# A change to a kernel

A Trainium2 kernel in Tile for eight cores. Each change is traced through the code before it is run; then its result is given, and at the end why.

## The inputs

From the reference program:

~~~python
D_MODEL = 1024
BATCH = 1
SEQ = 2048
DEPTH = 1
D_MIX = 2 * D_MODEL
D_MLSTM = D_MIX // 2
N_MLSTM_HEADS = 4
DV_HEAD = D_MLSTM // N_MLSTM_HEADS
DQK_HEAD = DV_HEAD // 2
D_QK = N_MLSTM_HEADS * DQK_HEAD
D_CONV = D_MIX - D_MLSTM
N_CONV_GROUPS = 16
CONV_WIDTH = 3
CHUNK = 64
EPS = 1e-6
SPLIT_SIZES = (D_QK, D_QK, D_MLSTM, D_MLSTM, D_MLSTM, N_MLSTM_HEADS, N_MLSTM_HEADS,
               D_CONV, D_CONV, D_CONV, D_CONV)
IN_COLS = 2 * D_QK + 3 * D_MLSTM + 2 * N_MLSTM_HEADS + 4 * D_CONV
kernel_name = "hymba_mlstm_shortconv_hybrid"
_drawn_inputs = setup_float32
def setup_float32(seed: int = 0) -> dict:
    key = jax.random.key(0)
    ks = jax.random.split(key, 11)
    x = jax.random.normal(ks[0], (BATCH, SEQ, D_MODEL), jnp.float32)
    norm_pre = 1.0 + 0.02 * jax.random.normal(ks[1], (DEPTH, D_MODEL), jnp.float32)
    norm_post = 1.0 + 0.02 * jax.random.normal(ks[2], (DEPTH, D_MODEL), jnp.float32)
    w_in = jax.random.normal(ks[3], (DEPTH, D_MODEL, IN_COLS), jnp.float32) * (D_MODEL ** -0.5)
    b_igate = 0.1 * jax.random.normal(ks[4], (DEPTH, N_MLSTM_HEADS), jnp.float32)
    b_fgate = (jnp.linspace(3.0, 6.0, N_MLSTM_HEADS, dtype=jnp.float32)[None, :]
               + 0.1 * jax.random.normal(ks[5], (DEPTH, N_MLSTM_HEADS), jnp.float32))
    head_norm = 1.0 + 0.02 * jax.random.normal(ks[6], (DEPTH, D_MLSTM), jnp.float32)
    conv_w = jax.random.normal(ks[7], (DEPTH, CONV_WIDTH, D_CONV), jnp.float32) * (CONV_WIDTH ** -0.5)
    conv_norm = 1.0 + 0.02 * jax.random.normal(ks[8], (DEPTH, D_CONV), jnp.float32)
    w_out = jax.random.normal(ks[9], (DEPTH, D_MIX, D_MODEL), jnp.float32) * (D_MIX ** -0.5)
    return {"x": x, "norm_pre": norm_pre, "norm_post": norm_post, "w_in": w_in,
            "b_igate": b_igate, "b_fgate": b_fgate, "head_norm": head_norm,
            "conv_w": conv_w, "conv_norm": conv_norm, "w_out": w_out}
def setup_float32(seed=0):
    import zlib
    import numpy as np
    out = dict(_drawn_inputs(seed))
    spreads = {}
    factors = {'norm_post': 11.309, 'b_igate': 64.0, 'head_norm': 34.611, 'conv_norm': 21.082}
    for name, (base, spread) in spreads.items():
        noise = np.random.default_rng([zlib.crc32(name.encode()), seed]).standard_normal(out[name].shape)
        drawn = base * np.exp(spread * noise) if base else spread * noise
        out[name] = __import__('jax').numpy.asarray(drawn.astype(out[name].dtype))
    for name, factor in factors.items():
        out[name] = (out[name] * factor).astype(out[name].dtype)
    return out
def setup_inputs():
    return {k: jnp.asarray(v).astype(jnp.bfloat16) for k, v in setup_float32(0).items()}
~~~

## The kernel

This version passes the check below.

~~~python
from contextlib import ExitStack
import concourse.bass as bass
import concourse.tile as tile
from concourse import mybir
from concourse.libnrt import PhysicalAddress, logical_to_physical_core_id
from concourse.replica_groups import get_dma_mask_from_physical
AF = mybir.ActivationFunctionType
OP = mybir.AluOpType
BF = mybir.dt.bfloat16
F32 = mybir.dt.float32
GROUPS = [list(range(8))]
P = 128
D = 1024
KT = 8
NS = 8
EPS = 1e-6
NEG = -1.0e30
SLOT = 264
def input_shard_spec():
    return {}
def kernel(tc, ins, outs):
    nc = tc.nc
    x, w_in, w_out = ins["x"][0], ins["w_in"][0], ins["w_out"][0]
    out = outs[0][0]
    nc.scalar.preload_act_table_set("natural_log_exp_and_others")
    sp_pid = nc.sync.partition_id()
    dve_pid = nc.vector.partition_id()
    with (
        tc.sbuf_pool(name="cst", bufs=1) as cst,
        tc.sbuf_pool(name="wts", bufs=1) as wts,
        tc.sbuf_pool(name="acts", bufs=1) as acts,
        tc.sbuf_pool(name="work", bufs=2) as work,
        tc.sbuf_pool(name="small", bufs=1) as small,
        tc.psum_pool(name="pp", bufs=3) as pp,
        tc.psum_pool(name="ps", bufs=2) as ps,
        tc.psum_pool(name="pq", bufs=3) as pq,
    ):
        region = ExitStack()
        region.enter_context(tc.manual_schedule(engines={
            mybir.EngineType.PE, mybir.EngineType.Activation, mybir.EngineType.DVE, mybir.EngineType.Pool}))
        row0 = (sp_pid % 2) * 1024
        x_sb = acts.tile([P, NS, D], BF, name="x_sb", tag="big0")
        w_vkg = acts.tile([P, KT, 392], BF, name="w_vkg", tag="recv")
        def wsrc(col, n):
            return w_in[:, bass.ds(col, n)].rearrange("(k p) c -> p k c", p=P)
        sh = sp_pid // 2
        dh = dve_pid // 2
        vecp = small.tile([8, P], BF, name="vecp")
        nc.scalar.dma_start(out=vecp[:], in_=ins["norm_pre"][0].rearrange("(k p) -> k p", p=P))
        nc.scalar.dma_start(out=w_vkg[:, :, 384:392], in_=wsrc(4096, 8))
        act_pid = nc.scalar.partition_id()
        nc.sync.dma_start(out=x_sb[:, 0, :], in_=x[bass.ds(row0, P), :])
        nc.sync.dma_start(out=x_sb[:, 1, :], in_=x[bass.ds(row0 + P, P), :])
        nc.sync.dma_start(out=w_vkg[:, :, 0:256], in_=wsrc(1024 + sh * 256, 256))
        nc.sync.dma_start(out=x_sb[:, 2, :], in_=x[bass.ds(row0 + 2 * P, P), :])
        nc.sync.dma_start(out=w_vkg[:, :, 256:384], in_=wsrc(512 + sh * 128, 128))
        nc.sync.dma_start(out=x_sb[:, 3, :], in_=x[bass.ds(row0 + 3 * P, P), :])
        for i in range(4, NS, 2):
            nc.sync.dma_start(
                out=x_sb[:, i:i + 2, :],
                in_=x[bass.ds(row0 + i * P, 2 * P), :].rearrange("(n p) d -> p n d", p=P),
            )
        vecs = small.tile([10, P], BF, name="vecs")
        gb_bias = small.tile([P, 2, 4], BF, name="gb_bias")
        nc.sync.dma_start(out=gb_bias[:, 0, :], in_=ins["b_igate"][0:1, :].partition_broadcast(P))
        nc.sync.dma_start(out=gb_bias[:, 1, :], in_=ins["b_fgate"][0:1, :].partition_broadcast(P))
        w_u = wts.tile([P, KT, 256], BF, name="w_u")
        w_gc = wts.tile([P, KT, 256], BF, name="w_gc")
        w_gb = wts.tile([P, KT, 256], BF, name="w_gb")
        w_zc = wts.tile([P, KT, 256], BF, name="w_zc")
        w_q = wts.tile([P, KT, 128], BF, name="w_q")
        w_o = wts.tile([P, KT, 256], BF, name="w_o")
        w_z = wts.tile([P, KT, 256], BF, name="w_z")
        for t, col, n in ((w_u, 4104, 256), (w_gc, 6152, 256), (w_gb, 5128, 256), (w_q, 0, 128), (w_zc, 7176, 256),
                          (w_z, 3072, 256), (w_o, 2048, 256)):
            nc.sync.dma_start(out=t[:], in_=wsrc(col + sh * n, n))
            if t is w_gc:
                nc.sync.dma_start(out=vecs[0:2, :], in_=ins["head_norm"][0, bass.ds(sh * 256, 256)].rearrange("(k p) -> k p", p=P))
                nc.sync.dma_start(out=vecs[2:4, :], in_=ins["conv_norm"][0, bass.ds(sh * 256, 256)].rearrange("(k p) -> k p", p=P))
                for j in range(3):
                    nc.sync.dma_start(out=vecs[4 + 2 * j:6 + 2 * j, :], in_=ins["conv_w"][0, j, bass.ds(sh * 256, 256)].rearrange("(k p) -> k p", p=P))
        wo = wts.tile([P, 16, D], BF, name="wo")
        for i in (2, 3, 0, 1):
            nc.sync.dma_start(
                out=wo[:, 4 * i:4 * i + 4, :],
                in_=w_out[512 * i:512 * i + 512, :].rearrange("(k p) c -> p k c", p=P),
            )
        gpost = cst.tile([P, 512], BF, name="gpost")
        xres = cst.tile([P, 2, 2, 512], BF, name="xres")
        for c in range(2):
            cs = slice(c * 512, c * 512 + 512)
            nc.sync.dma_start(out=gpost[c * 64:c * 64 + 64, :], in_=ins["norm_post"][0:1, cs].partition_broadcast(64))
            for g in range(2):
                for h in range(2):
                    nc.sync.dma_start(out=xres[c * 64:c * 64 + 64, g, h, :],
                                      in_=x[bass.ds(h * 1024 + g * 512 + sp_pid * 64, 64), cs])
        wz = work.tile([P, 512], BF, name="wz", tag="h2", bufs=8)
        nc.vector.memset(wz[:], 0.0)
        ident = cst.tile([P, P], BF, name="ident")
        identf = cst.tile([P, P], F32, name="identf")
        epst = cst.tile([P, 1], F32, name="epst")
        nc.gpsimd.memset(epst[:], EPS)
        nhalf = cst.tile([P, 1], F32, name="nhalf")
        nc.gpsimd.memset(identf[:], 1.0)
        nc.gpsimd.affine_select(out=identf[:], in_=identf[:], pattern=[[-1, P]], compare_op=OP.is_equal,
                                fill=0.0, base=0, channel_multiplier=1)
        nc.gpsimd.memset(nhalf[:], -0.5)
        nc.vector.tensor_copy(ident[:], identf[:])
        flags = small.tile([P, 2], F32, name="flags")
        nc.gpsimd.memset(flags[:, 0:1], 0.0)
        nc.gpsimd.memset(flags[:, 1:2], 1.0)
        later = small.tile([P, 1], F32, name="later")
        nc.vector.tensor_copy(later[:], flags[:, bass.ds(dve_pid % 2, 1)])
        g_pre = small.tile([P, 8], F32, name="g_pre")
        xT = acts.tile([P, KT, NS * P], BF, name="xT", tag="big1")
        k_sb = acts.tile([P, NS, P], BF, name="k_sb")
        kT = acts.tile([P, NS, P], BF, name="kT")
        v1 = acts.tile([P, NS, 257], BF, name="v1")
        graw = small.tile([P, NS, 8], F32, name="graw")
        ssx = small.tile([P, NS], F32, name="ssx")
        rsx = small.tile([P, NS], F32, name="rsx")
        ssb = small.tile([P, 2], F32, name="ssb")
        xn_l = {}
        def stats(i):
            junk = work.tile([P, D], BF, name="junk", tag="junk", bufs=1)
            c = 640 if i < 2 else D
            if i < 2:
                jv = work.tile([P, 512], BF, name="jv", tag="h2", bufs=8)
                nc.vector.scalar_tensor_tensor(jv[:, 0:D - c], x_sb[:, i, c:], 1.0 / D, x_sb[:, i, c:], op0=OP.mult,
                                               op1=OP.mult, accum_out=ssb[:, i:i + 1])
                nc.vector.tensor_scalar(ssb[:, i:i + 1], ssb[:, i:i + 1], EPS, None, op0=OP.add)
            nc.scalar.activation(junk[:, 0:c], x_sb[:, i, 0:c], AF.Square, scale=float(D) ** -0.5, accum_out=ssx[:, i:i + 1])
            nc.scalar.activation(rsx[:, i:i + 1], ssx[:, i:i + 1], AF.Ln, bias=ssb[:, i:i + 1] if i < 2 else epst[:])
            nc.scalar.activation(rsx[:, i:i + 1], rsx[:, i:i + 1], AF.Exp, scale=-0.5)
        def scale(i):
            xn = work.tile([P, D], BF, name="xn", tag="xn")
            nc.vector.tensor_scalar(xn[:], x_sb[:, i, :], rsx[:, i:i + 1], None, op0=OP.mult)
            xn_l[i] = xn
        px_l, pvk_l, pk_l = {}, {}, {}
        def tr(i):
            px_l[i] = ps.tile([P, KT, P], BF, name="px", tag="ps")
            for k in range(KT):
                nc.tensor.transpose(px_l[i][:, k, :], xn_l[i][:, k * P:(k + 1) * P], ident[:])
        def evac(i, h=None):
            js = slice(0, KT) if h is None else slice(4 * h, 4 * h + 4)
            nc.vector.tensor_tensor(
                xT[:, js, i * P:(i + 1) * P], px_l[i][:, js, :],
                g_pre[:, js].unsqueeze(2).to_broadcast([P, KT if h is None else 4, P]), op=OP.mult)
        def vproj(i, h):
            if not h:
                pvk_l[i] = pq.tile([P, 392], F32, name="pvk", tag="pq")
            for k in range(4 * h, 4 * h + 4):
                nc.tensor.matmul(pvk_l[i][:, 0:256], xT[:, k, i * P:(i + 1) * P], w_vkg[:, k, 0:256],
                                 start=(k == 0), stop=(k == KT - 1))
        def v_out(i):
            nc.scalar.activation(v1[:, i, 0:256], pvk_l[i][:, 0:256], AF.Copy)
        def kproj(i):
            pk_l[i] = pq.tile([P, 136], F32, name="pkg", tag="pq")
            for k in range(KT):
                nc.tensor.matmul(pk_l[i][:], xT[:, k, i * P:(i + 1) * P], w_vkg[:, k, 256:392],
                                 start=(k == 0), stop=(k == KT - 1))
        def k_out(i):
            nc.scalar.activation(k_sb[:, i, :], pk_l[i][:, 0:P], AF.Copy)
            nc.vector.tensor_copy(graw[:, i, :], pk_l[i][:, P:P + 8])
        def vkg(i):
            pvk = pvk_l[i] = pq.tile([P, 392], F32, name="pvk", tag="pq")
            for k in range(KT):
                nc.tensor.matmul(pvk[:], xT[:, k, i * P:(i + 1) * P], w_vkg[:, k, :],
                                 start=(k == 0), stop=(k == KT - 1))
        def kg_out(i):
            pvk = pvk_l[i]
            nc.scalar.activation(v1[:, i, 0:256], pvk[:, 0:256], AF.Copy)
            nc.scalar.activation(k_sb[:, i, :], pvk[:, 256:384], AF.Copy)
            nc.vector.tensor_copy(graw[:, i, :], pvk[:, 384:392])
        def kt(h):
            pk = pq.tile([P, 4, P], BF, name="pk", tag="pq")
            for j in range(4):
                nc.tensor.transpose(pk[:, j, :], k_sb[:, h * 4 + j, :], ident[:])
            nc.scalar.activation(kT[:, h * 4:h * 4 + 4, :], pk[:], AF.Copy)
        warm = pq.tile([P, 512], F32, name="warm", tag="pq")
        def warm_up(n):
            for _ in range(n):
                nc.tensor.matmul(warm[:], wz[:, 0:P], wz[:], start=True, stop=True)
        stats(0)
        warm_up(8)
        pvp = pq.tile([P, 8], BF, name="pvp", tag="pq")
        nc.tensor.transpose(pvp[:], vecp[:], ident[0:8, 0:8])
        nc.vector.tensor_copy(g_pre[:], pvp[:])
        warm_up(6)
        stats(1)
        scale(0)
        tr(0)
        scale(1)
        evac(0, 0)
        tr(1)
        stats(2)
        vproj(0, 0)
        evac(0, 1)
        vproj(0, 1)
        evac(1, 0)
        kproj(0)
        evac(1, 1)
        vproj(1, 0)
        vproj(1, 1)
        scale(2)
        tr(2)
        stats(3)
        evac(2, 0)
        scale(3)
        evac(2, 1)
        v_out(0)
        v_out(1)
        k_out(0)
        kproj(1)
        stats(4)
        for i in range(3, NS):
            tr(i)
            if i + 1 < NS:
                scale(i + 1)
            evac(i)
            if i + 2 < NS:
                stats(i + 2)
            vkg(i - 1)
            if i == 3:
                k_out(1)
            else:
                kg_out(i - 2)
        vkg(NS - 1)
        kg_out(NS - 2)
        kg_out(NS - 1)
        triu = cst.tile([P, P], F32, name="triu")
        nc.gpsimd.memset(triu[:], 1.0)
        nc.gpsimd.affine_select(out=triu[:], in_=triu[:], pattern=[[1, P]], compare_op=OP.is_ge,
                                fill=0.0, base=0, channel_multiplier=-1)
        ones1 = cst.tile([1, P], F32, name="ones1")
        nc.gpsimd.memset(ones1[:], 1.0)
        zero8 = cst.tile([NS, P], F32, name="zero8")
        nc.gpsimd.memset(zero8[:], 0.0)
        nc.gpsimd.memset(v1[:, :, 256:257], 1.0)
        send = acts.tile([P, SLOT], F32, name="send")
        nc.gpsimd.memset(send[:, 262:264], 0.0)
        pt = [acts.tile([P, 1026], BF, name=f"pt{t}") for t in range(2)]
        for t in range(2):
            nc.gpsimd.memset(pt[t][:, 0:2], 0.0)
        blk = cst.tile([P, P], BF, name="blk")
        nc.gpsimd.memset(blk[:], 0.0)
        nc.gpsimd.memset(blk[0:64, 0:64], 1.0 / 64)
        nc.gpsimd.memset(blk[64:128, 64:128], 1.0 / 64)
        sel = cst.tile([P, NS, P], BF, name="sel")
        wsp = cst.tile([P, 2, P], BF, name="wsp")
        nc.gpsimd.memset(wsp[:], 0.0)
        nc.gpsimd.memset(sel[:], 0.0)
        for q in range(3):
            nc.gpsimd.tensor_copy(sel[32 * q:32 * q + NS, :, :],
                                  identf[0:NS, 0:NS].unsqueeze(2).to_broadcast([NS, NS, P]))
        pair = cst.tile([P, 64], F32, name="pair")
        nc.gpsimd.tensor_tensor(pair[:], identf[:, 0:64], identf[:, 64:128], op=OP.add)
        mneg = cst.tile([P, P], BF, name="mneg")
        nc.gpsimd.memset(mneg[:], 0.0)
        nc.gpsimd.affine_select(out=mneg[:], in_=mneg[:], pattern=[[1, P]], compare_op=OP.is_ge,
                                fill=NEG, base=0, channel_multiplier=-1)
        yc = acts.tile([P, 2, 2, 512], BF, name="yc")
        rc = acts.tile([P, 2, 2, 8, 64], BF, name="rc")
        ym = acts.tile([P, 2, 2, 512], BF, name="ym")
        rm = [acts.tile([P, 2, 8, 64], BF, name=f"rm{g}") for g in range(2)]
        recv = acts.tile([P, 8, SLOT], F32, name="recv", tag="recv")
        fin = [acts.tile([P, 2, 8, 512], BF, name="fin0"), acts.tile([P, 2, 8, 512], BF, name="fin1", tag="big0")]
        cuts = [[(0, 512)], [(0, 512)], [(0, 256), (256, 512)], [(0, 256), (256, 512)]]
        nsem = [4, 5, 6, 8, 10]
        def gather(cc, u):
            g, h = u // 2, u % 2
            for arm in tc.SwitchCoreId([mybir.EngineType.Pool], n=256):
                rank = arm.logical % 8
                base = arm.logical - rank
                cores = [logical_to_physical_core_id(base + r, arm.node_id_4) for r in range(8)]
                assert cores[rank] == arm.pa.phys
                to = PhysicalAddress.from_phys(cores[0], node_id=arm.node_id_4)
                for b, cut in enumerate(cuts[u]):
                    cols = slice(*cut)
                    if rank:
                        cc.remote_dma(fin[g][:, h, rank, cols], fin[g][:, h, 0, cols], remote_sem=cc.sems[nsem[u] + b],
                                      pid=to.pnc, routing_id=to.rid,
                                      dma_engine_mask=get_dma_mask_from_physical(cores[rank], cores[0]))
                    else:
                        n = sum(get_dma_mask_from_physical(cores[r], cores[0]).bit_count() for r in range(1, 8))
                        cc.wait_inc(cc.sems[nsem[u] + b], n, acquire=[fin[g][:, h, 1:8, cols]])
            r0 = h * 1024 + g * 512
            own = 1 if u == 3 else 0
            jobs = [(0, 1, 0, 512)] * own + [(own, 8, lo, hi) for lo, hi in cuts[u]]
            for j0, j1, lo, hi in jobs:
                for c in range(2):
                    q, cond = ((nc.sync, sp_pid == 0), (nc.scalar, act_pid == 0))[max(c, j1 == 1) * (u == 3)]
                    q.dma_start(out=out[r0 + j0 * 64:r0 + j1 * 64, c * 512 + lo:c * 512 + hi].rearrange("(j r) d -> r j d", r=64),
                                in_=fin[g][c * 64:c * 64 + 64, h, j0:j1, lo:hi], cond=cond)
        with tc.collective(replica_groups=GROUPS, sems=nsem[4], shared_outs=[
                recv[:], rc[:], rm[0][:], rm[1][:], fin[0][:], fin[1][:]]) as cc:
            def group(wt, t, b, acc=None):
                acc = pp.tile([P, 512], F32, name="acc", tag="pp")
                for k in range(KT):
                    nc.tensor.matmul(acc[:], wt[:, k, t * P:(t + 1) * P],
                                     xT[:, k, b * 512:(b + 1) * 512], start=(k == 0), stop=(k == KT - 1))
                return acc
            def hb(b):
                return slice(b * 512, b * 512 + 512)
            li = small.tile([P, NS], F32, name="li")
            zf = small.tile([P, NS], F32, name="zf")
            bi = small.tile([P, 2], F32, name="bi")
            az = small.tile([P, NS], F32, name="az")
            lf = small.tile([P, NS], F32, name="lf")
            lib = small.tile([P, NS], F32, name="lib")
            g8 = small.tile([NS, 2, P], F32, name="g8")
            b8 = small.tile([NS, P], F32, name="b8")
            mu8 = small.tile([NS, P], F32, name="mu8")
            brow = small.tile([1, 2, NS], F32, name="brow")
            m1 = small.tile([1, NS], F32, name="m1")
            fcs = small.tile([1, NS], F32, name="fcs")
            row1 = small.tile([1, NS + 1], F32, name="row1")
            tot = small.tile([1, 1], F32, name="tot")
            w1 = small.tile([P, NS], F32, name="w1")
            kw1 = acts.tile([P, NS, P], BF, name="kw1", tag="kw")
            def gates0():
                nc.vector.tensor_copy(bi[:], gb_bias[:, :, bass.ds(dh, 1)].rearrange("p a b -> p (a b)"))
                nc.vector.tensor_scalar(li[:], graw[:, :, bass.ds(dh, 1)].rearrange("p a b -> p (a b)"), bi[:, 0:1], None, op0=OP.add)
                nc.vector.tensor_scalar(zf[:], graw[:, :, bass.ds(dh + 4, 1)].rearrange("p a b -> p (a b)"), bi[:, 1:2], None, op0=OP.add)
                nc.scalar.activation(az[:], zf[:], AF.Abs)
                nc.scalar.activation(az[:], az[:], AF.Exp, scale=-1.0)
                nc.scalar.activation(az[:], az[:], AF.Ln, bias=1.0)
                nc.vector.scalar_tensor_tensor(lf[:], zf[:], 0.0, az[:], op0=OP.min, op1=OP.subtract)
            def gates1():
                pb = pq.tile([P, NS], F32, name="pb", tag="pq")
                nc.tensor.matmul(pb[:], triu[:], lf[:], start=True, stop=True)
                pr = pq.tile([NS, 2, P], F32, name="pr", tag="pq")
                nc.tensor.matmul(pr[:, 0, :], li[:], identf[:], start=True, stop=True)
                nc.tensor.matmul(pr[:, 1, :], lf[:], identf[:], start=True, stop=True)
                nc.vector.tensor_copy(g8[:], pr[:])
                nc.vector.tensor_tensor_scan(b8[:], g8[:, 1, :], zero8[:], 0.0, op0=OP.add, op1=OP.add)
                nc.vector.tensor_tensor_scan(mu8[:], g8[:, 1, :], g8[:, 0, :], NEG, op0=OP.add, op1=OP.max)
                nc.vector.tensor_sub(lib[:], li[:], pb[:])
            def gates2():
                prow = pq.tile([1, 2, NS], F32, name="prow", tag="pq")
                nc.tensor.matmul(prow[:, 0, :], b8[:, P - 1:P], identf[0:NS, 0:NS], start=True, stop=True)
                nc.tensor.matmul(prow[:, 1, :], mu8[:, P - 1:P], identf[0:NS, 0:NS], start=True, stop=True)
                nc.vector.tensor_copy(brow[:], prow[:])
                nc.vector.tensor_tensor_scan(m1[:], brow[:, 0, :], brow[:, 1, :], 0.0, op0=OP.add, op1=OP.max)
                nc.vector.tensor_tensor_scan(fcs[:], brow[:, 0, :], zero8[0:1, 0:NS], 0.0, op0=OP.add, op1=OP.add)
                nc.vector.tensor_sub(tot[:], fcs[:, NS - 1:NS], m1[:, NS - 1:NS])
                nc.vector.tensor_sub(row1[:, 0:NS], brow[:, 0, :], fcs[:])
                nc.vector.tensor_scalar(row1[:, 0:NS], row1[:, 0:NS], tot[:], None, op0=OP.add)
                nc.vector.tensor_copy(row1[:, NS:NS + 1], m1[:, NS - 1:NS])
            def gates3():
                pb1 = pq.tile([P, NS + 1], F32, name="pb1", tag="pq")
                nc.tensor.matmul(pb1[:], ones1[:], row1[:], start=True, stop=True)
                nc.vector.tensor_add(w1[:], lib[:], pb1[:, 0:NS])
                nc.vector.tensor_copy(send[:, 257:258], pb1[:, NS:NS + 1])
                nc.scalar.activation(w1[:], w1[:], AF.Exp)
            def gates4():
                for c in range(NS):
                    nc.vector.tensor_scalar(kw1[:, c, :], k_sb[:, c, :], w1[:, c:c + 1], None, op0=OP.mult)
            def handoff():
                pC = pq.tile([P, 257], F32, name="pC", tag="pq")
                for c in range(NS):
                    nc.tensor.matmul(pC[:], kw1[:, c, :], v1[:, c, :], start=(c == 0), stop=(c == NS - 1))
                nc.vector.tensor_copy(send[:, 0:257], pC[:])
                inc = cc.remote_dma_broadcast_einops(recv[:], send[:], remote_sem=cc.sems[0], repeat="R p f -> S p R f")
                cc.wait_inc(cc.sems[0], inc, acquire=[recv[:]])
            vec = small.tile([P, 10], F32, name="vec")
            g_head = small.tile([P, 2], F32, name="g_head")
            g_conv = small.tile([P, 2], F32, name="g_conv")
            def vectors():
                pv = pq.tile([P, 10], BF, name="pv", tag="pq")
                nc.tensor.transpose(pv[:], vecs[:], ident[0:10, 0:10])
                nc.vector.tensor_copy(vec[:], pv[:])
                nc.vector.tensor_scalar(g_head[:], vec[:, 0:2], 4.0, None, op0=OP.mult)
                nc.vector.tensor_scalar(g_conv[:], vec[:, 2:4], 0.5, None, op0=OP.mult)
            u_l, cv_l, y_l, rst_l = {}, {}, {}, {}
            def u_evac(acc, t, b):
                u = work.tile([P, 512], BF, name="u_sb", tag="h2", bufs=8)
                nc.scalar.activation(u[:], acc[:], AF.Copy)
                u_l[t, b] = u
            def gc_evac(acc, t, b):
                nc.vector.tensor_tensor(pt[t][:, 2 + b * 512:514 + b * 512], acc[:], u_l[t, b][:], op=OP.mult)
                if b == 1:
                    nc.vector.tensor_copy(send[:, 258 + 2 * t:260 + 2 * t], pt[t][:, 1024:1026])
            def conv(t, b):
                if t not in cv_l:
                    cv_l[t] = work.tile([P, 1024], BF, name="cv", tag="xn")
                cv = cv_l[t]
                lo, hi = (0, 514) if b == 0 else (514, 1024)
                c1 = work.tile([P, 514], BF, name="c1", tag="junk", bufs=1)
                cc1 = c1[:, 0:hi - lo]
                nc.vector.tensor_scalar(cv[:, lo:hi], pt[t][:, lo:hi], vec[:, 4 + t:5 + t], None, op0=OP.mult)
                nc.vector.tensor_scalar(cc1, pt[t][:, lo + 1:hi + 1], vec[:, 6 + t:7 + t], None, op0=OP.mult)
                nc.vector.tensor_add(cv[:, lo:hi], cv[:, lo:hi], cc1)
                nc.vector.tensor_scalar(cc1, pt[t][:, lo + 2:hi + 2], vec[:, 8 + t:9 + t], None, op0=OP.mult)
                nc.vector.tensor_add(cv[:, lo:hi], cv[:, lo:hi], cc1)
            def halo(t):
                cv = cv_l[t]
                nc.vector.scalar_tensor_tensor(cv[:, 0:2], ho[:, 258 + 2 * t:260 + 2 * t], vec[:, 4 + t:5 + t], cv[:, 0:2],
                                               op0=OP.mult, op1=OP.add)
                nc.vector.scalar_tensor_tensor(cv[:, 0:1], ho[:, 259 + 2 * t:260 + 2 * t], vec[:, 6 + t:7 + t], cv[:, 0:1],
                                               op0=OP.mult, op1=OP.add)
            y = [acts.tile([P, 1024], BF, name=f"y{t}") for t in range(2)]
            sq_l = {}
            def gb_evac(acc, t, b):
                nc.vector.tensor_tensor(y[t][:, hb(b)], acc[:], cv_l[t][:, hb(b)], op=OP.mult)
                sq = work.tile([P, 512], BF, name="sq", tag="h2", bufs=8)
                nc.gpsimd.tensor_tensor(sq[:], y[t][:, hb(b)], y[t][:, hb(b)], op=OP.mult)
                sq_l[t, b] = sq
            def gnorm(t, b):
                pm = ps.tile([P, 512], F32, name="pm", tag="ps")
                nc.tensor.matmul(pm[:], blk[:], sq_l[t, b][:], start=True, stop=True)
                lg = work.tile([P, 512], F32, name="lg", tag="lg", bufs=2)
                nc.scalar.activation(lg[:], pm[:], AF.Ln, bias=epst[:])
                rst = work.tile([P, 512], BF, name="rst", tag="h2", bufs=8)
                nc.scalar.activation(rst[:], lg[:], AF.Exp, scale=-0.5)
                rst_l[t, b] = rst
            def yscale(t, b):
                nc.vector.tensor_tensor(y[t][:, hb(b)], y[t][:, hb(b)], rst_l[t, b][:], op=OP.mult)
            th_l = {}
            def tanh(key, acc):
                th = work.tile([P, 512], BF, name="th", tag="h2", bufs=8)
                nc.scalar.activation(th[:], acc[:], AF.Tanh, scale=0.5)
                th_l[key] = (th, acc)
            def yc_out(t, b):
                th, acc = th_l["zc", t, b]
                nc.vector.scalar_tensor_tensor(th[:], th[:], 1.0, acc[:], op0=OP.add, op1=OP.mult)
                nc.vector.scalar_tensor_tensor(yc[:, t, b], y[t][:, hb(b)], g_conv[:, t:t + 1], th[:], op0=OP.mult, op1=OP.mult)
            def yc_send():
                inc = cc.remote_dma_broadcast_einops(rc[:].rearrange("p i g R f -> p (i g) (R f)"),
                                                     yc[:].rearrange("p i g f -> p (i g) f"), remote_sem=cc.sems[1],
                                                     rearrange="R p i (S f) -> S p i (R f)")
                cc.wait_inc(cc.sems[1], inc, acquire=[rc[:]])
            qT = acts.tile([P, 1024], BF, name="qT")
            ho = acts.tile([P, SLOT], F32, name="ho")
            m2 = small.tile([1, NS + 1], F32, name="m2")
            mprev8 = small.tile([NS, 1], F32, name="mprev8")
            m8 = small.tile([NS, P], F32, name="m8")
            wi8 = small.tile([NS, 2, P], F32, name="wi8")
            wr1 = small.tile([NS, 2, P], F32, name="wr1")
            wmid = small.tile([NS, 2, P], BF, name="wmid")
            row2 = small.tile([1, 2, NS], F32, name="row2")
            cb = acts.tile([P, NS, 257], BF, name="cb")
            kw2 = acts.tile([P, NS, P], BF, name="kw2", tag="kw")
            w2d = small.tile([P, 2, NS], F32, name="w2d")
            em = small.tile([P, NS], F32, name="em")
            st_l = [ho]
            def prelude0():
                nc.vector.tensor_scalar(ho[:], recv[:, bass.ds((dve_pid + 7) % 8, 1), :].rearrange("p a f -> p (a f)"),
                                        later[:], None, op0=OP.mult)
                nc.vector.tensor_copy(m2[:, 0:1], ho[0:1, 257:258])
                nc.vector.tensor_tensor_scan(m2[:, 1:NS + 1], brow[:, 0, :], brow[:, 1, :], ho[0:1, 257:258], op0=OP.add, op1=OP.max)
                nc.gpsimd.tensor_copy(cb[:, 0, :], ho[:, 0:257])
            def prelude1():
                pmc = pq.tile([NS, 1], F32, name="pmc", tag="pq")
                nc.tensor.matmul(pmc[:], m2[:, 0:NS], ones1[:, 0:1], start=True, stop=True)
                nc.vector.tensor_copy(mprev8[:], pmc[:])
                nc.vector.scalar_tensor_tensor(m8[:], b8[:], mprev8[:], mu8[:], op0=OP.add, op1=OP.max)
                nc.vector.tensor_sub(row2[:, 0, :], brow[:, 0, :], m2[:, 1:NS + 1])
                nc.vector.tensor_add(row2[:, 1, :], row2[:, 0, :], m2[:, 0:NS])
                nc.vector.tensor_sub(wi8[:, 0, :], b8[:], m8[:])
                nc.vector.tensor_scalar(wi8[:, 1, :], wi8[:, 0, :], mprev8[:], None, op0=OP.add)
            def prelude2():
                pem = pq.tile([P, NS], F32, name="pem", tag="pq")
                nc.tensor.matmul(pem[:], m8[:], identf[0:NS, 0:NS], start=True, stop=True)
                pb2 = pq.tile([P, 2, NS], F32, name="pb2", tag="pq")
                nc.tensor.matmul(pb2[:], ones1[:], row2[:], start=True, stop=True)
                nc.vector.tensor_add(w2d[:, 0, :], lib[:], pb2[:, 0, :])
                nc.vector.tensor_copy(w2d[:, 1, :], pb2[:, 1, :])
                nc.scalar.activation(em[:], pem[:], AF.Exp, scale=-1.0)
                nc.scalar.activation(w2d[:], w2d[:], AF.Exp)
                nc.vector.tensor_copy(wsp[0:NS], wi8[:])
                nc.vector.tensor_sub(wr1[:], wi8[:], wsp[0:NS])
                nc.vector.tensor_copy(wsp[32:32 + NS], wr1[:])
                nc.vector.tensor_copy(wmid[:], wr1[:])
                nc.vector.tensor_sub(wsp[64:64 + NS], wr1[:], wmid[:])
            def keys2():
                for c in range(NS - 1):
                    nc.gpsimd.tensor_scalar(kw2[:, c, :], k_sb[:, c, :], w2d[:, 0, c:c + 1], None, op0=OP.mult)
            def state(c):
                pU = pq.tile([P, 257], F32, name="pU", tag="pq")
                nc.tensor.matmul(pU[:], kw2[:, c, :], v1[:, c, :], start=True, stop=True)
                nst = work.tile([P, 257], F32, name="nst", tag="nst")
                nc.vector.scalar_tensor_tensor(nst[:], st_l[-1][:, 0:257], w2d[:, 1, c:c + 1], pU[:], op0=OP.mult, op1=OP.add)
                nc.gpsimd.tensor_copy(cb[:, c + 1, :], nst[:])
                st_l.append(nst)
            ie = acts.tile([P, NS, P], BF, name="ie")
            ed = acts.tile([P, NS, P], BF, name="ed")
            qs = acts.tile([P, NS, P], BF, name="qs")
            def wrows(c2):
                pw = ps.tile([P, 2, 2, P], F32, name="pw", tag="ps")
                for j in range(2):
                    nc.tensor.matmul(pw[:, 0, j, :], sel[0:72, c2 + j, :], wsp[0:72, 0, :], start=True, stop=False)
                    nc.tensor.matmul(pw[:, 0, j, :], ident[:], mneg[:], start=False, stop=True)
                    nc.tensor.matmul(pw[:, 1, j, :], sel[0:72, c2 + j, :], wsp[0:72, 1, :], start=True, stop=True)
                nc.scalar.activation(ie[:, c2:c2 + 2, :], pw[:, 1, :, :], AF.Exp)
                for j in range(2):
                    nc.scalar.activation(ed[:, c2 + j, :], pw[:, 0, j, :], AF.Exp, bias=lib[:, c2 + j:c2 + j + 1])
            def q_evac(acc, b):
                nc.scalar.activation(qT[:, hb(b)], acc[:], AF.Copy, scale=float(P) ** -0.5)
            def q_scale(b):
                nc.vector.tensor_tensor(qs[:, 4 * b:4 * b + 4, :], qT[:, hb(b)].rearrange("p (c t) -> p c t", c=4),
                                        ie[:, 4 * b:4 * b + 4, :], op=OP.mult)
            dn = small.tile([P, NS], F32, name="dn")
            ssh = small.tile([P, NS], F32, name="ssh")
            rsh = small.tile([P, NS], F32, name="rsh")
            hT = [acts.tile([P, 2, 512], BF, name=f"hT{g}") for g in range(2)]
            sd_l, pn_l, hn_l = {}, {}, {}
            def scores(c):
                pS = pq.tile([P, P], F32, name="pS", tag="pq")
                nc.tensor.matmul(pS[:], kT[:, c, :], qT[:, c * P:(c + 1) * P], start=True, stop=True)
                sd = work.tile([P, P], BF, name="sd", tag="sd")
                nc.vector.tensor_tensor(sd[:], pS[:], ed[:, c, :], op=OP.mult)
                sd_l[c] = sd
            def values(c):
                cs = slice(c, c + 1)
                pn = ps.tile([P, 257], F32, name="pn", tag="ps")
                nc.tensor.matmul(pn[:], qs[:, c, :], cb[:, c, :], start=True, stop=False)
                nc.tensor.matmul(pn[:], sd_l[c][:], v1[:, c, :], start=False, stop=True)
                jk = work.tile([P, 256], BF, name="jk", tag="jk")
                nc.scalar.activation(jk[:], pn[:, 0:256], AF.Square, accum_out=ssh[:, cs])
                nc.vector.scalar_tensor_tensor(dn[:, cs], pn[:, 256:257], -1.0, em[:, cs], op0=OP.mult, op1=OP.max)
                nc.vector.tensor_scalar(dn[:, cs], pn[:, 256:257], dn[:, cs], 16.0 * EPS ** 0.5, op0=OP.max, op1=OP.mult)
                pn_l[c] = pn
            def rstd(c):
                cs = slice(c, c + 1)
                nc.vector.scalar_tensor_tensor(rsh[:, cs], dn[:, cs], dn[:, cs], ssh[:, cs], op0=OP.mult, op1=OP.add)
                nc.gpsimd.tensor_tensor(rsh[:, cs], rsh[:, cs], nhalf[:], op=OP.pow)
            def hnorm(c):
                hn = work.tile([P, 256], BF, name="hn", tag="hn", bufs=3)
                nc.scalar.activation(hn[:], pn_l[c][:, 0:256], AF.Copy, scale=rsh[:, c:c + 1])
                hn_l[c] = hn
            def flip(c):
                phT = pq.tile([P, 2, P], BF, name="phT", tag="pq")
                for t in range(2):
                    nc.tensor.transpose(phT[:, t, :], hn_l[c][:, t * P:(t + 1) * P], ident[:])
                nc.scalar.activation(hT[c // 4][:, :, c % 4 * P:c % 4 * P + P], phT[:], AF.Copy)
            def z_part(g, t):
                th, acc = th_l["z", g, t]
                nc.vector.scalar_tensor_tensor(th[:], th[:], 1.0, acc[:], op0=OP.add, op1=OP.mult)
            def ym_out(g, t):
                sz, th = th_l["z", g, t][0], th_l["o", g, t][0]
                nc.vector.scalar_tensor_tensor(sz[:], th[:], 1.0, sz[:], op0=OP.add, op1=OP.mult)
                nc.vector.scalar_tensor_tensor(ym[:, g, t, :], hT[g][:, t, :], g_head[:, t:t + 1], sz[:],
                                               op0=OP.mult, op1=OP.mult)
            def ym_send(g):
                inc = cc.remote_dma_broadcast_einops(rm[g][:].rearrange("p i R f -> p i (R f)"), ym[:, g], remote_sem=cc.sems[2 + g],
                                                     rearrange="R p i (S f) -> S p i (R f)")
                cc.wait_inc(cc.sems[2 + g], inc, acquire=[rm[g][:]])
            slots = []
            def slot(wt, t, b, evac):
                slots.append((wt, t, b, evac))
            for t, b in ((0, 1), (1, 1), (0, 0), (1, 0)):
                slot(w_u, t, b, lambda acc, t=t, b=b: u_evac(acc, t, b))
                slot(w_gc, t, b, lambda acc, t=t, b=b: gc_evac(acc, t, b))
            for t in range(2):
                for b in (1, 0):
                    slot(w_gb, t, b, lambda acc, t=t, b=b: gb_evac(acc, t, b))
            for b in range(2):
                slot(w_q, 0, b, lambda acc, b=b: q_evac(acc, b))
            for t in range(2):
                for b in range(2):
                    slot(w_zc, t, b, lambda acc, t=t, b=b: tanh(("zc", t, b), acc))
            for g in range(2):
                for t in range(2):
                    slot(w_z, t, g, lambda acc, t=t, g=g: tanh(("z", g, t), acc))
                    slot(w_o, t, g, lambda acc, t=t, g=g: tanh(("o", g, t), acc))
            pre, mid, post = {}, {}, {}
            def at(table, s, fn, *args):
                table.setdefault(s, []).append(lambda: fn(*args))
            at(pre, 0, gates0)
            at(post, 0, kt, 1)
            at(post, 0, gates1)
            at(post, 1, gates2)
            at(post, 2, gates3)
            at(post, 2, vectors)
            at(pre, 3, gates4)
            at(post, 3, handoff)
            at(post, 4, conv, 0, 1)
            at(post, 5, conv, 1, 1)
            at(post, 6, prelude0)
            at(post, 7, prelude1)
            at(post, 7, conv, 0, 0)
            at(post, 8, prelude2)
            at(post, 8, halo, 0)
            at(pre, 9, conv, 1, 0)
            at(pre, 9, halo, 1)
            at(post, 9, keys2)
            at(post, 10, wrows, 0)
            at(post, 10, wrows, 2)
            at(post, 11, wrows, 4)
            at(post, 12, wrows, 6)
            for s, ps_, (t, b) in ((11, 13, (0, 1)), (12, 14, (0, 0)), (13, 15, (1, 1)), (13, 15, (1, 0))):
                at(post, s, gnorm, t, b)
                at(pre, ps_, yscale, t, b)
            at(pre, 14, q_scale, 0)
            at(pre, 15, q_scale, 1)
            for i in range(4):
                at(pre, 15 + i, yc_out, i // 2, i % 2)
            at(post, 18, yc_send)
            C0 = 13
            for c in range(NS):
                at(pre, C0 + 2 + c, hnorm, c)
            for s in range(C0 - 1, C0 + NS + 4):
                if 0 <= s - C0 < NS:
                    at(mid, s, scores, s - C0)
                if 0 <= s - C0 + 1 < NS - 1:
                    at(mid, s, state, s - C0 + 1)
                if 0 <= s - C0 - 1 < NS:
                    at(mid, s, values, s - C0 - 1)
                    at(mid, s, rstd, s - C0 - 1)
                if 0 <= s - C0 - 3 < NS:
                    at(post, s, flip, s - C0 - 3)
            for g in range(2):
                for t in range(2):
                    at(pre, 19 + 4 * g + 2 * t, z_part, g, t)
                    at(pre, 20 + 4 * g + 2 * t, ym_out, g, t)
                at(pre, 22 + 4 * g, ym_send, g)
            kt(0)
            for s, (wt, t, b, evac) in enumerate(slots):
                acc = group(wt, t, b)
                for fn in pre.pop(s, ()):
                    fn()
                for fn in mid.pop(s, ()):
                    fn()
                evac(acc)
                for fn in post.pop(s, ()):
                    fn()
            rcv = rc[:].rearrange("p i g R f -> p i g (R f)")
            sso = small.tile([P, 4, 2], F32, name="sso")
            rso = small.tile([P, 4], F32, name="rso")
            pieces = [(0, 384), (384, 512)]
            acc_l, o1_l = {}, {}
            def out_c(u):
                g, h = u // 2, u % 2
                acc_l[u] = [pool.tile([P, hi - lo], F32, name="po", tag=tag)
                            for (pool, tag), (lo, hi) in zip(((pp, "pp"), (pq, "pq")), pieces)]
                for acc, (lo, hi) in zip(acc_l[u], pieces):
                    for e in range(8):
                        f = e // 2 * P + h * 64
                        for c in range(2):
                            nc.tensor.matmul(acc[c * 64:c * 64 + 64, :], rcv[:, e % 2, g, f:f + 64],
                                             wo[:, 8 + e, c * 512 + lo:c * 512 + hi], start=(e == 0), stop=False)
            def out_m(u):
                g, h = u // 2, u % 2
                rmv = rm[g][:].rearrange("p i R f -> p i (R f)")
                for acc, (lo, hi) in zip(acc_l[u], pieces):
                    for e in range(8):
                        f = e // 2 * P + h * 64
                        for c in range(2):
                            nc.tensor.matmul(acc[c * 64:c * 64 + 64, :], rmv[:, e % 2, f:f + 64],
                                             wo[:, e, c * 512 + lo:c * 512 + hi], start=False, stop=(e == 7))
            def stat(u):
                o1 = o1_l[u] = work.tile([P, 512], F32, name="o1", tag="lg", bufs=2)
                for i, (lo, hi) in enumerate(pieces):
                    acc = acc_l[u][i]
                    junk = work.tile([P, 512], BF, name="junk", tag="h2", bufs=8)
                    nc.scalar.activation(junk[:, 0:hi - lo], acc[:], AF.Square, accum_out=sso[:, u, i:i + 1])
                    nc.vector.tensor_tensor(o1[:, lo:hi], acc[:], gpost[:, lo:hi], op=OP.mult)
            def final(u):
                psr = ps.tile([P, 1], F32, name="psr", tag="ps")
                for i in range(2):
                    for c in range(2):
                        nc.tensor.matmul(psr[c * 64:c * 64 + 64, :], pair[:], sso[:, u, i:i + 1], start=(i == 0), stop=(i == 1))
                nc.scalar.activation(rso[:, u:u + 1], psr[:], AF.Sqrt, scale=1.0 / D, bias=epst[:])
                nc.vector.reciprocal(rso[:, u:u + 1], rso[:, u:u + 1])
                for lo, hi in cuts[u]:
                    nc.vector.scalar_tensor_tensor(fin[u // 2][:, u % 2, 0, lo:hi], o1_l[u][:, lo:hi], rso[:, u:u + 1],
                                                   xres[:, u // 2, u % 2, lo:hi], op0=OP.mult, op1=OP.add)
            out_c(0)
            for s in sorted(set(pre) | set(mid) | set(post)):
                for fn in pre.pop(s, []) + mid.pop(s, []) + post.pop(s, []):
                    fn()
            nc.scalar.preload_act_table_set("sqrt_and_others")
            out_m(0)
            stat(0)
            out_c(1)
            final(0)
            region.close()
            region.enter_context(tc.manual_schedule(engines={
                mybir.EngineType.PE, mybir.EngineType.Activation, mybir.EngineType.DVE}))
            gather(cc, 0)
            out_m(1)
            stat(1)
            out_c(2)
            final(1)
            gather(cc, 1)
            out_m(2)
            stat(2)
            out_c(3)
            final(2)
            gather(cc, 2)
            out_m(3)
            stat(3)
            final(3)
            region.close()
            gather(cc, 3)
~~~

## The check

Each version is built for the chip and then run in the instruction-level simulator with its race detector on. The run must end, and the outputs must be finite and agree with the reference within bounds. A version can fail by a data race, a semaphore race, a deadlock, NaN or inf, wrong values, a read of memory that it has not written, or a refusal by the build. The simulator fills memory that was never written with NaN and refuses most reads of bytes that still belong to an earlier tile. Tile gives a tile its slot at its first write; tiles of one tag take their slots in the order in which the code first writes them, while other ready work may be reordered; a deadlock over slots is found when the kernel is built. The race detector takes semaphore waits and drains, with what follows from them, as order. Queue order serves between TensorE's matmuls and transposes, except in the row-tile case below; on another engine it does not order a compute instruction's write after an earlier compute instruction's read, whatever the distance. It also counts as data races, when nothing orders them, two engines on one PSUM bank and 32-partition quadrant, reads included; two matmuls from different row tiles of one tiling mode into one bank and quadrant; and two Pool instructions in which different Q7 cores both read or both write the same 16 partitions, the cores being counted from each operand's start partition. A wait on an engine's compute instruction covers its earlier compute instructions. Most reads of SBUF or PSUM bytes last written under another tensor's name are refused, padding included.

## Change 1, to the kernel above

~~~diff
--- before.py
+++ after.py
@@ -42,11 +42,11 @@
         x_sb = acts.tile([P, NS, D], BF, name="x_sb", tag="big0")
         w_vkg = acts.tile([P, KT, 392], BF, name="w_vkg", tag="recv")
         def wsrc(col, n):
-            return w_in[:, bass.ds(col, n)].rearrange("(k p) c -> p k c", p=P)
+            return w_in[:, bass.ds(col, n)].rearrange("(p k) c -> p k c", p=P)
         sh = sp_pid // 2
         dh = dve_pid // 2
-        vecp = small.tile([8, P], BF, name="vecp")
-        nc.scalar.dma_start(out=vecp[:], in_=ins["norm_pre"][0].rearrange("(k p) -> k p", p=P))
+        g_pre = small.tile([P, 8], BF, name="g_pre")
+        nc.scalar.dma_start(out=g_pre[:], in_=ins["norm_pre"][0].rearrange("(p k) -> p k", p=P))
         nc.scalar.dma_start(out=w_vkg[:, :, 384:392], in_=wsrc(4096, 8))
         act_pid = nc.scalar.partition_id()
         nc.sync.dma_start(out=x_sb[:, 0, :], in_=x[bass.ds(row0, P), :])
@@ -111,7 +111,6 @@
         nc.gpsimd.memset(flags[:, 1:2], 1.0)
         later = small.tile([P, 1], F32, name="later")
         nc.vector.tensor_copy(later[:], flags[:, bass.ds(dve_pid % 2, 1)])
-        g_pre = small.tile([P, 8], F32, name="g_pre")
         xT = acts.tile([P, KT, NS * P], BF, name="xT", tag="big1")
         k_sb = acts.tile([P, NS, P], BF, name="k_sb")
         kT = acts.tile([P, NS, P], BF, name="kT")
@@ -138,14 +137,17 @@
             xn_l[i] = xn
         px_l, pvk_l, pk_l = {}, {}, {}
         def tr(i):
-            px_l[i] = ps.tile([P, KT, P], BF, name="px", tag="ps")
-            for k in range(KT):
-                nc.tensor.transpose(px_l[i][:, k, :], xn_l[i][:, k * P:(k + 1) * P], ident[:])
+            px_l[i] = ps.tile([P, 4, P], F32, name="px", tag="ps")
+            for j in range(4):
+                nc.tensor.transpose(px_l[i][:, j, :], xn_l[i][:].bitcast(F32)[:, j::4], identf[:])
         def evac(i, h=None):
-            js = slice(0, KT) if h is None else slice(4 * h, 4 * h + 4)
+            js = slice(0, 4) if h is None else slice(2 * h, 2 * h + 2)
+            n = js.stop - js.start
             nc.vector.tensor_tensor(
-                xT[:, js, i * P:(i + 1) * P], px_l[i][:, js, :],
-                g_pre[:, js].unsqueeze(2).to_broadcast([P, KT if h is None else 4, P]), op=OP.mult)
+                xT[:, 2 * js.start:2 * js.stop, i * P:(i + 1) * P].rearrange("p (j s) r -> p j s r", s=2),
+                px_l[i][:, js, :].bitcast(BF).rearrange("p j (r s) -> p j s r", s=2),
+                g_pre[:, 2 * js.start:2 * js.stop].rearrange("p (j s) -> p j s", s=2).unsqueeze(3).to_broadcast([P, n, 2, P]),
+                op=OP.mult)
         def vproj(i, h):
             if not h:
                 pvk_l[i] = pq.tile([P, 392], F32, name="pvk", tag="pq")
@@ -182,12 +184,7 @@
             for _ in range(n):
                 nc.tensor.matmul(warm[:], wz[:, 0:P], wz[:], start=True, stop=True)
         stats(0)
-        warm_up(8)
-        pvp = pq.tile([P, 8], BF, name="pvp", tag="pq")
-        nc.tensor.transpose(pvp[:], vecp[:], ident[0:8, 0:8])
-        nc.vector.tensor_copy(g_pre[:], pvp[:])
-        warm_up(6)
-        stats(1)
+        warm_up(13)
         scale(0)
         tr(0)
         scale(1)
@@ -473,9 +470,8 @@
                 nc.vector.tensor_copy(wsp[32:32 + NS], wr1[:])
                 nc.vector.tensor_copy(wmid[:], wr1[:])
                 nc.vector.tensor_sub(wsp[64:64 + NS], wr1[:], wmid[:])
-            def keys2():
-                for c in range(NS - 1):
-                    nc.gpsimd.tensor_scalar(kw2[:, c, :], k_sb[:, c, :], w2d[:, 0, c:c + 1], None, op0=OP.mult)
+            def keys2(c):
+                nc.gpsimd.tensor_scalar(kw2[:, c, :], k_sb[:, c, :], w2d[:, 0, c:c + 1], None, op0=OP.mult)
             def state(c):
                 pU = pq.tile([P, 257], F32, name="pU", tag="pq")
                 nc.tensor.matmul(pU[:], kw2[:, c, :], v1[:, c, :], start=True, stop=True)
@@ -527,13 +523,14 @@
                 nc.gpsimd.tensor_tensor(rsh[:, cs], rsh[:, cs], nhalf[:], op=OP.pow)
             def hnorm(c):
                 hn = work.tile([P, 256], BF, name="hn", tag="hn", bufs=3)
-                nc.scalar.activation(hn[:], pn_l[c][:, 0:256], AF.Copy, scale=rsh[:, c:c + 1])
+                nc.scalar.activation(hn[:].rearrange("p (c s) -> p s c", s=2), pn_l[c][:, 0:256].rearrange("p (s c) -> p s c", s=2),
+                                 AF.Copy, scale=rsh[:, c:c + 1])
                 hn_l[c] = hn
             def flip(c):
-                phT = pq.tile([P, 2, P], BF, name="phT", tag="pq")
-                for t in range(2):
-                    nc.tensor.transpose(phT[:, t, :], hn_l[c][:, t * P:(t + 1) * P], ident[:])
-                nc.scalar.activation(hT[c // 4][:, :, c % 4 * P:c % 4 * P + P], phT[:], AF.Copy)
+                phT = pq.tile([P, P], F32, name="phT", tag="pq")
+                nc.tensor.transpose(phT[:], hn_l[c][:].bitcast(F32), identf[:])
+                nc.scalar.activation(hT[c // 4][:, :, c % 4 * P:c % 4 * P + P],
+                                     phT[:].bitcast(BF).rearrange("p (r s) -> p s r", s=2), AF.Copy)
             def z_part(g, t):
                 th, acc = th_l["z", g, t]
                 nc.vector.scalar_tensor_tensor(th[:], th[:], 1.0, acc[:], op0=OP.add, op1=OP.mult)
@@ -584,12 +581,10 @@
             at(post, 8, halo, 0)
             at(pre, 9, conv, 1, 0)
             at(pre, 9, halo, 1)
-            at(post, 9, keys2)
-            at(post, 10, wrows, 0)
-            at(post, 10, wrows, 2)
-            at(post, 11, wrows, 4)
-            at(post, 12, wrows, 6)
-            for s, ps_, (t, b) in ((11, 13, (0, 1)), (12, 14, (0, 0)), (13, 15, (1, 1)), (13, 15, (1, 0))):
+            for c in range(NS - 1):
+                at(post, 9 + c, keys2, c)
+            for s, ps_, (t, b) in ((10, 12, (0, 1)), (11, 13, (0, 0)), (12, 14, (1, 1)), (13, 15, (1, 0))):
+                at(post, s, wrows, 2 * (s - 10))
                 at(post, s, gnorm, t, b)
                 at(pre, ps_, yscale, t, b)
             at(pre, 14, q_scale, 0)
~~~

### Trace

1. The diff, hunk by hunk:
   - `wsrc`: the row split becomes `(p k)`. This touches `w_vkg`, `w_u`, `w_gc`, `w_gb`, `w_zc`, `w_q`, `w_o`, `w_z`.
   - `vecp` goes. `g_pre` becomes a BF tile [128, 8] filled by DMA, and its F32 declaration further down goes.
   - `tr`/`evac`: four F32 transposes replace eight BF ones, in `px` (tag "ps"). The evacuation reads PSUM through a BF bitcast into `xT`.
   - Start-up: both `warm_up` calls, the `pvp` block and `stats(1)` are deleted, and `warm_up(13)` is added.
   - `keys2` takes a chunk index.
   - `hnorm`/`flip`: `hn` is written interleaved, and one F32 transpose goes into `phT` (tag "pq").
   - Table: `keys2(c)` at post 9..15, `wrows` at post 10..13, `gnorm` at post 10..13, `yscale` at pre 12..15.

2. Does the contraction still pair the right rows? `wsrc` now puts row 8p+k at `[p, k]`. In `tr`, `xn_l[i][:].bitcast(F32)` is [128, 512], and word m holds elements 2m and 2m+1. `[:, j::4]` takes m = 4p+j, for p = 0..127. For j=0, p=0 these are elements 0 and 1; for j=2, p=64 they are 516 and 517; for j=3, p=127 they are 1022 and 1023. So `px[p, j, r]` holds elements 8p+2j+s of row r. `evac` writes k = 2j+s, so `xT[p, k, r]` is element 8p+k. This agrees with the weight's row 8p+k in `vproj`, `kproj`, `vkg` and `group`. `wo` has its own rearrange and is untouched.

3. Is the gain right? `g_pre` from `"(p k) -> p k"` holds element 8p+k. The view `"p (j s) -> p j s"` with a broadcast over r gives gain 8p+2j+s. The input is bfloat16 already, so nothing is lost by a BF tile. The DMA `nc.scalar.dma_start(out=g_pre[:], ...)` writes all of it before the first `evac`, under that name.

4. Are the F32 transpose and its evacuation legal? `px` is 4*128*4 = 2048 bytes, one bank. The Trainium skill's PSUM page says that a transpose writes the input dtype uncast, so the words pass as pairs of BF values. The same page allows VectorE reads of PSUM at any dtype aligned to its element size, and at most one tensor input from PSUM. The inputs are `px` in PSUM and `g_pre` in SBUF, and `xT` in SBUF is the output. The PSUM pattern has j, s and r: three free dimensions, inside the three-dimensional tensor-tensor layout. `evac(0, 0)` covers j = 0, 1 and so k = 0..3, which is exactly what `vproj(0, 0)` reads; `evac(0, 1)` gives k = 4..7.

5. Start-up hunk: what did the removed lines feed? `pvp` fed only the old `g_pre`, now filled by DMA, and `vecp` has no other reader. `stats(1)` is different. It wrote `ssb[:, 1:2]`, `ssx[:, 1:2]` and, through `nc.scalar.activation(rsx[:, i:i + 1], ...)`, `rsx[:, 1:2]`. Is it called anywhere else?
   - Remaining calls: `stats(0)`, `stats(2)`, `stats(3)`, `stats(4)`.
   - Loop calls `stats(i + 2)`: i=3 gives 5, i=4 gives 6, i=5 gives 7, and i=6 and i=7 are barred by `if i + 2 < NS`.
   - The set is 0, 2, 3, 4, 5, 6, 7. Index 1 is missing.

6. Does the reader remain? `scale(1)` still stands after `tr(0)`, and runs `nc.vector.tensor_scalar(xn[:], x_sb[:, i, :], rsx[:, i:i + 1], None, op0=OP.mult)` with i=1. That reads `rsx[:, 1:2]` on all 128 partitions. `rsx` comes from `small` with one buffer and a tag of its own. Every other write to it is column 0 or columns 2..7, because each `stats(i)` writes a single column. No memset covers the tile. So those four bytes per partition have no writer before or after, in any schedule and on every core.

7. What follows from that read? No earlier tile held those bytes, so they are never-written memory, which the simulator fills with NaN. The `xn` of block 1 would be NaN in all 1024 columns, and `tr(1)`, `evac(1, 0)`, the K/V projection and the output would carry it. The fault at its origin is the read of the unwritten scalar column. NaN values are its consequence.

8. Is `hnorm`/`flip` consistent? The output `"p (c s) -> p s c"` sends source column s*128+c to position 2c+s, and both s values fill all 256 elements. The F32 word c is then the pair (c, 128+c). After the transpose, `phT` partition c holds both halves per row, and `"p (r s) -> p s r"` gives `hT[c, s, row]` = column s*128+c. `flip` formerly put column t*128+c at `[c, t]`, so it matches. `phT` is 512 bytes, within a bank. ScalarE may read PSUM as BF.

9. Is `keys2(c)` on time? It sits at post 9+c, and `state(c)` at mid 12+c: c=0 is 9 against 12, c=3 is 12 against 15, c=6 is 15 against 18. `w2d` is written in `prelude2` at post 8. `kw2` takes the "kw" slot of `kw1`, whose last readers are the `handoff` matmuls at post 3.

10. Are `wrows` and `gnorm` on time? `wrows(0)`, `(2)`, `(4)`, `(6)` fall at post 10, 11, 12, 13. `q_scale(0)` at pre 14 needs chunks 0..3, from 10 and 11; `q_scale(1)` at pre 15 needs 4..7, from 12 and 13. `scores(0)` at mid 13 needs `ed` chunk 0, from 10. The `sq` tiles come from slots 8, 9, 10, 11 in the order (0,1), (0,0), (1,1), (1,0), each two slots before its `gnorm`. `yscale(0,0)` at pre 13 precedes `yc_out(0,0)` at pre 15, and `yscale(1,0)` at pre 15 precedes `yc_out(1,0)` at pre 17.

11. Can the "ps" slots stall? Two buffers serve `pw`, then `pm`, in each of slots 10..13. Each is drained by ScalarE in the same order as it is allocated. `pn` of `values(0)` follows at mid 14, after `pw` and `pm` of slot 13. No later instruction is needed to free an earlier slot, so no cycle shows.

12. Weighing: the layout changes agree with each other, and the table moves keep every producer ahead of its reader. The deletion of `stats(1)` leaves `scale(1)` reading a column of `rsx` that nothing writes, on every schedule, early in the run. The forecast is a failure by a read of never-written memory. A report of the same fault as NaN on the way is the nearest alternative.

Verdict before the run: it reads memory that it has not written, or goes out of bounds (chance of passing: 3 in 100).

### Result

The version read memory that it had not written, or went out of bounds.

~~~text
concourse.bass_interp.WorkerFailure: Worker process crashed during simulation: 1 (exit code 1), 2 (exit code 1), 3 (exit code 1), 4 (exit code 1), 5 (exit code 1), 6 (exit code 1), 7 (exit code 1), 8 (exit code 1)
Worker 1 raised RuntimeError: Attempt to read data for sbuf tensor rsx_202 (id: 34) accessed memory that's uninitialized
(The other workers' errors are in this exception's `raised`, and on stderr.)
~~~

## Trying a fix

Steps 5 to 7 already found this fault: the uninitialized read of `rsx_202` on workers 1 to 8 is `scale(1)` reading `rsx[:, 1:2]`, whose only writer, `stats(1)`, the change deleted. That call has to stand again before `scale(1)`.

~~~diff
--- before.py
+++ after.py
@@ -186,4 +186,5 @@
         stats(0)
         warm_up(13)
+        stats(1)
         scale(0)
         tr(0)
~~~

With `stats(1)` back, the calls cover 0 to 7, so `scale` reads only written columns of `rsx`. The call takes one `junk` and one `jv` tile in the same order as in the passing kernel, so no new slot pressure arises. What the early stop may still hide is the F32 transposes, their BF views of PSUM and the moved table entries; the trace's index checks on them hold on recount, which leaves a small risk. Chance of passing: 90 in 100.

The patched version passed the check.

The run confirms that the single line `stats(1)`, put back before `scale(0)`, cures the fault: column 1 of `rsx` now has its writer. In this simulated check (it was not run on a chip) nothing further showed behind the early stop. Nothing of the layout or table changes is given up, and `warm_up(13)` stays. Those hunks passed together; none was tested alone.

## Why change 1 failed

The deciding rule comes from the check: most reads of bytes that were never written are refused, the read of `rsx[:, 1:2]` by this `tensor_scalar` among them, and no order of instructions supplies a missing writer. Before the change `stats(1)` stood between `warm_up(6)` and `scale(0)`, so column 1 was written before `scale(1)` read it.

On a chip (not run) the code settles it: block 1 would be scaled by leftover bytes instead of its inverse norm, so wrong results are to be expected.

The trace in hindsight. The forecast was right. Step 5 decided it by listing the calls, and step 6 by matching the missing index to the read that remained; both hold.

Step 7's NaN path was conditional: the run stopped at the read, so it was never reached. The patched version passes with the transposes, the `keys2` split and the moved `wrows` and `gnorm` unchanged, which bears out the conclusions of steps 2 to 4 and 8 to 11 for the simulator only.

To carry over. When a start-up block is removed along with a step that became needless, list the remaining calls of each per-index helper by index and match them to the reads: here `scale(1)` outlived `stats(1)`.
